# A change to a kernel

A Trainium2 kernel in Tile. Each change is traced through the code before it is run; then its result is given, and at the end why.

## The inputs

From the reference program:

~~~python
D_MODEL = 2048
BATCH = 1
SEQ = 256
DEPTH = 2
HEAD_DIM = 128
ROPE_THETA = 10000.0
NORM_EPS = 1e-6
D_FF = 4 * D_MODEL
N_MIX_HEADS = D_MODEL // HEAD_DIM
MOBA_HEADS = N_MIX_HEADS // 2
MOBA_BLOCK = 256
MOBA_TOPK = 3
SWA_HEADS = N_MIX_HEADS - MOBA_HEADS
SWA_KV_HEADS = 2
SWA_WINDOW = 128
FOX_HEADS = N_MIX_HEADS // 2
FOX_Q_BLOCK = 128
NSA_HEADS = N_MIX_HEADS - FOX_HEADS
NSA_KV_HEADS = 2
NSA_CMP_LEN = 32
NSA_CMP_STRIDE = 16
NSA_SLC_BLOCK = 64
NSA_SLC_TOPK = 16
NSA_WINDOW = 512
BAND_BLOCK = 128
Q_CHUNK = 64
NEG_INF = -1e30
N_EVEN = (DEPTH + 1) // 2
N_ODD = DEPTH // 2
EVEN_WIDTHS = (MOBA_HEADS * HEAD_DIM,) * 3 + (SWA_HEADS * HEAD_DIM, SWA_KV_HEADS * HEAD_DIM, SWA_KV_HEADS * HEAD_DIM)
ODD_WIDTHS = ((FOX_HEADS * HEAD_DIM,) * 3 + (FOX_HEADS, NSA_HEADS * HEAD_DIM)
              + (NSA_KV_HEADS * HEAD_DIM,) * 6 + (NSA_HEADS * 3,))
EVEN_IN = sum(EVEN_WIDTHS)
ODD_IN = sum(ODD_WIDTHS)
MIX_OUT = N_MIX_HEADS * HEAD_DIM
def setup_inputs(seed: int = 0) -> dict:
    key = jax.random.key(seed)
    ks = jax.random.split(key, 21)
    nrm = lambda k, shape, scale: jax.random.normal(k, shape, jnp.float32) * scale
    L, hd = NSA_CMP_LEN, HEAD_DIM
    return {
        'x': nrm(ks[0], (BATCH, SEQ, D_MODEL), 1.0),
        'c': nrm(ks[1], (BATCH, D_MODEL), 1.0),
        'norm_mix_g': 1.0 + nrm(ks[2], (DEPTH, D_MODEL), 0.02),
        'norm_mlp_g': 1.0 + nrm(ks[3], (DEPTH, D_MODEL), 0.02),
        'ada_w': nrm(ks[4], (DEPTH, D_MODEL, 6 * D_MODEL), 0.5 * D_MODEL ** -0.5),
        'ada_b': nrm(ks[5], (DEPTH, 6 * D_MODEL), 0.02),
        'mlp_up': nrm(ks[6], (DEPTH, D_MODEL, D_FF), D_MODEL ** -0.5),
        'mlp_down': nrm(ks[7], (DEPTH, D_FF, D_MODEL), D_FF ** -0.5),
        'even_w_in': nrm(ks[8], (N_EVEN, D_MODEL, EVEN_IN), D_MODEL ** -0.5),
        'even_sinks': nrm(ks[9], (N_EVEN, SWA_HEADS), 0.5),
        'even_w_out': nrm(ks[10], (N_EVEN, MIX_OUT, D_MODEL), MIX_OUT ** -0.5),
        'odd_w_in': nrm(ks[11], (N_ODD, D_MODEL, ODD_IN), D_MODEL ** -0.5),
        'fox_forget_b': 3.0 + nrm(ks[12], (N_ODD, FOX_HEADS), 0.5),
        'nsa_k_pos': nrm(ks[13], (N_ODD, L, hd), 0.1),
        'nsa_k_w1': nrm(ks[14], (N_ODD, L * hd, hd), (L * hd) ** -0.5),
        'nsa_k_w2': nrm(ks[15], (N_ODD, hd, hd), hd ** -0.5),
        'nsa_v_pos': nrm(ks[16], (N_ODD, L, hd), 0.1),
        'nsa_v_w1': nrm(ks[17], (N_ODD, L * hd, hd), (L * hd) ** -0.5),
        'nsa_v_w2': nrm(ks[18], (N_ODD, hd, hd), hd ** -0.5),
        'odd_w_out': nrm(ks[19], (N_ODD, MIX_OUT, D_MODEL), MIX_OUT ** -0.5),
        'final_norm_g': 1.0 + nrm(ks[20], (D_MODEL,), 0.02),
    }
def setup_inputs(seed=0):
    import zlib
    import numpy as np
    out = dict(_drawn_inputs(seed))
    spreads = {}
    factors = {'norm_mix_g': 8.0,
     'norm_mlp_g': 4.517,
     'even_sinks': 8.0,
     'fox_forget_b': 4.374,
     'nsa_k_pos': 26.855,
     'nsa_k_w1': 4.583,
     'nsa_k_w2': 4.388,
     'nsa_v_pos': 61.896,
     'final_norm_g': 8.14}
    for name, (base, spread) in spreads.items():
        noise = np.random.default_rng([zlib.crc32(name.encode()), seed]).standard_normal(out[name].shape)
        drawn = base * np.exp(spread * noise) if base else spread * noise
        out[name] = __import__('jax').numpy.asarray(drawn.astype(out[name].dtype))
    for name, factor in factors.items():
        out[name] = (out[name] * factor).astype(out[name].dtype)
    return out
~~~

## The kernel

This version passes the check below. Parts that the changes do not touch are left out, as marked.

~~~python
import math
from collections import deque
from contextlib import ExitStack, nullcontext
import numpy as np
import concourse.bacc as _bacc
import concourse.bass as bass
import concourse.tile as tile
from concourse import mybir
from concourse import mybir as _mybir
from concourse.bass_utils import run_bass_kernel_spmd
F32 = mybir.dt.float32
F32R = mybir.dt.float32r
AF = mybir.ActivationFunctionType
ALU = mybir.AluOpType
AX = mybir.AxisListType
PSUM = bass.MemoryType.PSUM
D = 2048
S = 256
KT = D // 128
HD = 128
DFF = 4 * D
SCALE = HD ** -0.5
EPS = 1e-6
NEG = -1e30
C_COS, C_SX, C_MASK, C_CMP, C_RV, C_TRI, C_ID = 0, 256, 512, 1152, 1182, 1183, 1567
C_SEL = 1695
C_TOT = 1727
KS = 2
K2C = 2
NBIG = 32
NW = 4
NS = 4
SC1_T = "1101"
SH1_T = "1100"
G1_T = "1111"
SC2_T = "0000"
SH2_T = "0101"
G2_T = "0100"
R_K1 = 1.0
R_K1B = 1.6
R_OUT = 0.7
R_K2 = 0.9
R_M0 = 0.6
R_ODD = 0.2
R_ODD2 = 1.0
R_M1 = 2.2
L1_T = "000000"
RELU_A = True
GATE = True
NORM_A = False
def _constants():
    c = np.zeros((128, C_TOT), np.float32)
    inv = (np.float32(1.0) / (np.float32(10000.0) ** (np.arange(0, HD, 2, dtype=np.float32) / np.float32(HD)))).astype(np.float32)
    ang = (np.arange(S, dtype=np.float32)[:, None] * inv[None, :]).astype(np.float32)
    cos, sin = np.cos(ang).T.astype(np.float32), np.sin(ang).T.astype(np.float32)
    c[:64, C_COS:C_COS + S] = cos
# ... lines 57 to 59 left out
    i = np.arange(128)
    tri = np.where(i[None, :] <= i[:, None], 0.0, NEG).astype(np.float32)
    band = np.where(i[None, :] > i[:, None], 0.0, NEG).astype(np.float32)
    c[:, C_MASK:C_MASK + 128] = tri
    c[:, C_MASK + 256:C_MASK + 384] = tri
# ... lines 65 to 67 left out
    for qt in range(2):
        ok = (16 * n[None, :] + 31) <= (qt * 128 + i)[:, None]
        c[:, C_CMP + 15 * qt:C_CMP + 15 * qt + 15] = np.where(ok, 0.0, NEG)
    c[:, C_RV] = (i >= 31)
    up = (i[:, None] <= i[None, :]).astype(np.float32)
    c[:, C_TRI:C_TRI + 128] = up
    c[:, C_TRI + 128:C_TRI + 256] = 1.0
    c[:, C_TRI + 256:C_TRI + 384] = up
    c[:, C_ID:C_ID + 128] = np.eye(128, dtype=np.float32)
    c[:, C_SEL:C_SEL + 32] = np.tile(np.eye(32, dtype=np.float32), (4, 1))
    return c
def build(tc, consts, x, c, norm_mix_g, norm_mlp_g, ada_w, ada_b, mlp_up, mlp_down, even_w_in, even_sinks,
# ... lines 80 to 82 left out
    V, A, T, G, SP = nc.vector, nc.scalar, nc.tensor, nc.gpsimd, nc.sync
    ctx = ExitStack()
    with ctx:
        def pool(name, **kw):
            return ctx.enter_context(tc.tile_pool(name=name, **kw))
        const = pool("const", bufs=1)
        wst = pool("wst", bufs=NS)
        whp = pool("whp", bufs=NW)
        wlp = pool("wlp", bufs=NW)
        big = pool("big", bufs=NBIG)
        att = pool("att", bufs=1)
        wrk = pool("wrk", bufs=2)
        tmp = pool("tmp", bufs=4)
        sml = pool("sml", bufs=4)
        psm = pool("psm", bufs=4, space=PSUM)
        psa = pool("psa", bufs=2, space=PSUM)
        psx = pool("psx", bufs=1, space=PSUM)
        cst = const.tile([128, C_TOT], F32, name="cst")
        cos, sx = cst[:, C_COS:C_COS + S], cst[:, C_SX:C_SX + S]
        mask = cst[:, C_MASK:C_MASK + 640]
        ident = cst[:, C_ID:C_ID + 128]
        ones = cst[:, C_TRI + 128:C_TRI + 256]
        xT = const.tile([128, KT, S], F32, name="xT")
        xs = const.tile([128, KT, 2 * S], F32R, name="xs")
        colA = const.tile([128, 80], F32, name="colA")
        adab = const.tile([128, 192], F32, name="adab")
        mod = const.tile([128, 12, KT], F32, name="mod")
        cond = const.tile([128, KT], F32, name="cond")
        sinkb = const.tile([128, 8], F32, name="sinkb")
        sacc = const.tile([128, S], F32, name="sacc")
        Rs = sacc
        def aux(shape=(128, 512)):
            return psx.tile(list(shape), F32, tag="aux", name="aux")
        def bank():
            return psa.tile([128, 512], F32, tag="bank", name="bank")
        def t256(shape=(128, S)):
            return tmp.tile(list(shape), F32, tag="t", name="t")
        def pair():
            return tmp.tile([128, 2, S], F32, tag="t2", name="t2", bufs=2)
        def u_tile():
            return big.tile([128, 2, S], F32, tag="b", name="u")
        def s32(shape=(128, 32)):
            return sml.tile(list(shape), F32, tag="s", name="s", bufs=5)
        last = []
        def square_add(kt, first):
            if first:
                A.activation(sacc, xT[:, kt, :], AF.Square)
            else:
                s = t256()
                A.activation(s, xT[:, kt, :], AF.Square)
                if kt == KT - 1:
                    last.append(s)
                else:
                    V.tensor_tensor(sacc, sacc, s, op=ALU.add)
        crow = big.tile([16, 128], F32, tag="b", name="crow")
        rows = big.tile([96, 3, 128], F32, tag="b", name="rows")
        A.dma_start(crow, c.rearrange("o (k p) -> (o k) p", p=128))
        SP.dma_start(cst[:, C_TRI:C_TOT], consts[:, C_TRI:C_TOT])
        xtok = [wst.tile([128, D], F32, tag="w", name="xtok") for _ in range(2)]
        for j in range(2):
            SP.dma_start(xtok[j], x[0, 128 * j:128 * j + 128, :])
        A.dma_start(rows[0:32, 0, :], norm_mix_g.rearrange("l (k p) -> (l k) p", p=128))
        A.dma_start(rows[32:64, 0, :], norm_mlp_g.rearrange("l (k p) -> (l k) p", p=128))
        A.dma_start(rows[64:80, 0, :], final_norm_g.rearrange("(k p) -> k p", p=128))
        for l in range(2):
            A.dma_start(rows[:, 1 + l, :], ada_b[l].rearrange("(k p) -> k p", p=128))
        A.dma_start(cst[:, 0:C_TRI], consts[:, 0:C_TRI])
        srow = att.tile([1, 8], F32, tag="srow", name="srow")
        A.dma_start(srow, even_sinks)
        fb = const.tile([8, 1], F32, name="fb")
        A.dma_start(fb, fox_forget_b.rearrange("o h -> h o"))
        ps = aux()
        T.transpose(ps[:, 0:16], crow, ident[0:16, 0:16])
        th = s32()
        A.activation(th[:, 0:KT], ps[:, 0:16], AF.Tanh, scale=0.5)
        V.tensor_scalar(th[:, 0:KT], th[:, 0:KT], 1.0, 0.5, op0=ALU.add, op1=ALU.mult)
        V.tensor_tensor(cond, th[:, 0:KT], ps[:, 0:16], op=ALU.mult)
        for k2 in range(KT // 2):
            ps = aux((128, 2, S))
            for kk in range(2):
                for j in range(2):
                    T.transpose(ps[:, kk, 128 * j:128 * j + 128], xtok[j][:, 128 * (2 * k2 + kk):128 * (2 * k2 + kk) + 128], ident)
            A.activation(xT[:, 2 * k2:2 * k2 + 2, :], ps, AF.Copy)
            for kk in range(2):
                square_add(2 * k2 + kk, k2 + kk == 0)
        ps = aux()
        T.transpose(ps[:, 0:80], rows[0:80, 0, :], ident[0:80, 0:80])
        V.tensor_copy(colA, ps[:, 0:80])
        for l in range(2):
            ps = aux()
            T.transpose(ps[:, 0:96], rows[:, 1 + l, :], ident[0:96, 0:96])
            V.tensor_copy(adab[:, 96 * l:96 * l + 96], ps[:, 0:96])
        ps = aux()
        T.matmul(ps[:, 0:8], ones[0:1, :], srow, start=True, stop=True)
        V.tensor_copy(sinkb, ps[:, 0:8])
        gate = {}
        def after(e):
            return tc.issue_after(gate[e]) if e in gate else nullcontext()
        def ada(l, s, c0, cw, tensor):
            kn = D // cw
            if tensor:
                row = psx.tile([128, 512], F32, tag="row", name="row")
            else:
                acc = wrk.tile([128, 1024], F32, tag="acc", name="acc")[:, 0:cw]
            for t in range(KT // kn):
                w = wst.tile([128, kn, cw], F32, tag="w", name="wa")
                SP.dma_start(w, ada_w[l, 128 * kn * t:128 * kn * (t + 1), D * s + c0:D * s + c0 + cw].rearrange("(k p) n -> p k n", p=128))
                for i in range(kn):
                    k = kn * t + i
                    hold = after("V")
                    if tensor:
                        T.matmul(row[32 * i:32 * i + 32, :], cond[:, k:k + 1].to_broadcast([128, 32]), w[:, i, :], start=t == 0, stop=t == KT // kn - 1,
                                 tile_position=(0, 32 * i))
                    elif k == 0:
                        with hold:
                            V.tensor_scalar(acc, w[:, i, :], cond[:, 0:1], None, op0=ALU.mult)
                    else:
                        with hold:
                            V.scalar_tensor_tensor(acc, w[:, i, :], cond[:, k:k + 1], acc, op0=ALU.mult, op1=ALU.add)
                if t == KT // kn - 1:
                    n = cw // 128
                    red = s32()
                    if tensor:
                        acc = wrk.tile([128, 1024], F32, tag="acc", name="acc")[:, 0:512]
                        A.activation(acc, row, AF.Copy)
                    for b in range(n // 4):
                        ps = aux((128, 4, 128))
                        for i in range(4):
                            T.transpose(ps[:, i, :], acc[:, 512 * b + 128 * i:512 * b + 128 * i + 128], ident)
                        src = ps.rearrange("p a (j q) -> p a j q", q=32)[:, :, :, 0] if tensor else ps
                        V.tensor_reduce(red[:, 4 * b:4 * b + 4], src, AX.X, ALU.add)
                    k0 = c0 // 128
                    m = mod[:, 6 * l + s, k0:k0 + n]
                    a0 = 96 * l + 16 * s + k0
                    V.tensor_tensor(m, red[:, 0:n], adab[:, a0:a0 + n], op=ALU.add)
                    if s in (1, 4):
                        g0 = (0 if s == 1 else 32) + 16 * l + k0
                        V.scalar_tensor_tensor(m, m, 1.0, colA[:, g0:g0 + n], op0=ALU.add, op1=ALU.mult)
                yield t == KT // kn - 1
        fill = deque()
        credit = [0.0]
        rate = [0.0]
        def queue(l, s, tensor, part=None):
            cw = 512 if tensor or part is not None else 1024
            for c0 in range(0, D, cw) if part is None else (512 * part,):
                fill.append(((l, s), ada(l, s, c0, cw, tensor)))
        def pump():
            while fill:
                if next(fill[0][1]):
                    fill.popleft()
                return
        def tick():
            credit[0] += rate[0]
            while credit[0] >= 1.0:
                credit[0] -= 1.0
                pump()
        def need(left, *keys):
            while sum(k in keys for k, _ in fill) > left:
                pump()
        def load(W, r0, kn, c0, ncol):
            w = wst.tile([128, kn, ncol], F32, tag="w", name="w")
            SP.dma_start(w, W[r0:r0 + 128 * kn, c0:c0 + ncol].rearrange("(k p) n -> p k n", p=128))
            parts = []
            for g in range(0, kn, KS):
                wh = whp.tile([128, KS, ncol], F32R, tag="wh", name="wh")
                wl = wlp.tile([128, KS, ncol], F32R, tag="wl", name="wl")
                with after("A"):
                    A.activation(wh, w[:, g:g + KS, :], AF.Copy)
                with after("V"):
                    V.tensor_tensor(wl, w[:, g:g + KS, :], wh.bitcast(F32), op=ALU.subtract)
                parts.extend((wh[:, k, :], wl[:, k, :]) for k in range(KS))
            return parts
        def mm_tile():
            return psm.tile([128, 512], F32, tag="mm", name="mm")
        def mm_T(P, ws, c0, m, rhs, first, last):
            for k, (wh, wl) in enumerate(ws):
                f, e = first and k == 0, last and k == len(ws) - 1
                T.matmul(P[0:m, 0:512], wh[:, c0:c0 + m], rhs[k], start=f, stop=False)
                T.matmul(P[0:m, 0:256], wl[:, c0:c0 + m], rhs[k][:, 0:256], start=False, stop=e)
        def mm_1(P, ws, c0, rhs, first, last):
            for k, (wh, wl) in enumerate(ws):
                f, e = first and k == 0, last and k == len(ws) - 1
                hi, lo = rhs[k][:, 0:256], rhs[k][:, 256:512]
                for i, (a, b) in enumerate(((wh, hi), (wh, lo), (wl, hi))):
                    T.matmul(P[:, 0:256], a[:, c0:c0 + 128], b, start=f and i == 0, stop=e and i == 2)
        def mm_V(Ps, ws, c0, n, k0, first, last):
            for j in range(2):
                for k, (wh, wl) in enumerate(ws):
                    f, e = first and k == 0, last and k == len(ws) - 1
                    hi = xs[:, k0 + k, 128 * j:128 * j + 128]
                    lo = xs[:, k0 + k, S + 128 * j:S + 128 * j + 128]
                    T.matmul(Ps[j][:, 0:n], hi, wh[:, c0:c0 + n], start=f, stop=False)
                    T.matmul(Ps[j][:, 0:n], hi, wl[:, c0:c0 + n], start=False, stop=False)
                    T.matmul(Ps[j][:, 0:n], lo, wh[:, c0:c0 + n], start=False, stop=e)
        def xs_rhs(k0, n=4):
            return [xs[:, k0 + k, :] for k in range(n)]
        def proj(W, c0, outs):
            Ps = []
            off = 0
            for kind, n, ev in outs:
                Ps.append((off, [mm_tile() for _ in range(n // 128 if kind == "T" else 2)]))
                off += n
            for g in range(4):
                ws = load(W, 512 * g, 4, c0, off)
                if hgen:
                    ia, iv = hgen.popleft()()
                    if g == 0 and GATE:
                        gate.update(A=ia.ins, V=iv.ins)
                tick()
                for (kind, n, ev), (o, P) in zip(outs, Ps):
                    if kind == "T":
                        for mt in range(n // 128):
                            mm_T(P[mt], ws, o + 128 * mt, 128, xs_rhs(4 * g), g == 0, g == 3)
                            if g == 3:
                                ev(mt, P[mt])
                    else:
                        mm_V(P, ws, o, n, 4 * g, g == 0, g == 3)
                        if g == 3:
                            for j in range(2):
                                ev(j, P[j])
            gate.clear()
        def kproj(W, g, c0, outs):
            ws = load(W, 512 * g, 4, c0, 512)
            tick()
            for o, kind, dst in outs:
                P = mm_tile()
                for h in range(2):
                    for k, (wh, wl) in enumerate(ws):
                        if kind == "T":
                            hi, lo = xs[:, 4 * g + k, 0:S], xs[:, 4 * g + k, S:2 * S]
                            c = o + 128 * h
                            tri3 = ((wh[:, c:c + 128], hi), (wh[:, c:c + 128], lo), (wl[:, c:c + 128], hi))
                            d = P[:, 256 * h:256 * h + 256]
                        else:
                            j, n, c = (h, 256, o) if kind == "V2" else (kind, 256, o + 256 * h)
                            hi = xs[:, 4 * g + k, 128 * j:128 * j + 128]
                            lo = xs[:, 4 * g + k, S + 128 * j:S + 128 * j + 128]
                            tri3 = ((hi, wh[:, c:c + n]), (hi, wl[:, c:c + n]), (lo, wh[:, c:c + n]))
                            d = P[:, 256 * h:256 * h + 256]
                        for i, (a, b) in enumerate(tri3):
                            T.matmul(d, a, b, start=k == 0 and i == 0, stop=k == 3 and i == 2)
                d = dst.rearrange("p a b -> p (a b)")
                if g == 0:
                    A.activation(d, P, AF.Copy)
                else:
                    V.tensor_tensor(d, P, d, op=ALU.add)
        def join(P, dst, n=128):
            s = t256()
            A.activation(s[0:n], P[0:n, 256:512], AF.Copy)
            V.tensor_tensor(dst, P[0:n, 0:256], s[0:n], op=ALU.add)
        def rope(dst, u):
            t2 = pair()
            sxb, cosb = sx.unsqueeze(1).to_broadcast([128, 2, S]), cos.unsqueeze(1).to_broadcast([128, 2, S])
            A.activation(t2[0:64], u[64:128], AF.Copy)
            A.activation(t2[64:128], u[0:64], AF.Copy)
            V.tensor_tensor(t2, t2, sxb, op=ALU.mult)
            V.tensor_tensor(u, u, cosb, op=ALU.mult)
            V.tensor_tensor(dst, u, t2, op=ALU.add)
        def split_to(dst, src):
            A.activation(dst[:, 0:S], src, AF.Copy)
            V.tensor_tensor(dst[:, S:2 * S], src, dst[:, 0:S].bitcast(F32), op=ALU.subtract)
        def hs_early(n):
            ts = [hs_tile() for _ in range(n)]
            for t in ts:
                G.memset(t[:, 0:1].bitcast(F32), 0.0)
            return ts
        def hs_tile():
            return big.tile([128, 2 * S], F32R, tag="b", name="hs")
        def st32():
            return att.tile([128, 32], F32, tag="st", name="st", bufs=4)
        def rstd(ss):
            v, r = s32(), s32()
            V.tensor_scalar(v[:, 0:2], ss, 1.0 / D, EPS, op0=ALU.mult, op1=ALU.add)
            V.memset(v[:, 2:4], -0.5)
            G.tensor_tensor(r[:, 0:2], v[:, 0:2], v[:, 2:4], op=ALU.pow)
            return r
        def sumsq():
            ps = aux()
            sq = last.pop()
            for j in range(2):
                T.matmul(ps[:, j:j + 1], sacc[:, 128 * j:128 * j + 128], ones[:, 0:1], start=True, stop=False)
                T.matmul(ps[:, j:j + 1], sq[:, 128 * j:128 * j + 128], ones[:, 0:1], start=False, stop=True)
            return ps[:, 0:2]
        def norm_scale(ss, keep=True):
            r = rstd(ss)
            R = aux()
            dg = t256()
            for j in range(2):
                V.tensor_scalar(dg[:, 128 * j:128 * j + 128], ident, r[:, j:j + 1], None, op0=ALU.mult)
            T.matmul(R[:, 0:S], ones, dg, start=True, stop=True)
            if keep:
                A.activation(Rs, R[:, 0:S], AF.Copy)
            return R[:, 0:S]
        def make_h(l, sh, sc, R, ks=range(KT)):
            for k in ks:
                t = t256()
                b = mod[:, 6 * l + sh, k:k + 1]
                V.scalar_tensor_tensor(t, xT[:, k, :], mod[:, 6 * l + sc, k:k + 1], R, op0=ALU.mult, op1=ALU.mult)
                ia = A.activation(xs[:, k, 0:S], t, AF.Identity, bias=b)
                iv = V.scalar_tensor_tensor(xs[:, k, S:2 * S], t, b, xs[:, k, 0:S].bitcast(F32), op0=ALU.add, op1=ALU.subtract)
            return ia, iv
        hgen = deque()
        def lazy_h(l, sh, sc, R):
            for g in range(4):
                hgen.append(lambda g=g: make_h(l, sh, sc, R, range(4 * g, 4 * g + 4)))
        ot = []
        def residual(l, s, sq, final=False):
            def ev(mt, P, blk, one):
                kt = 4 * blk + mt
                g = mod[:, 6 * l + s, kt:kt + 1]
                V.scalar_tensor_tensor(xT[:, kt, :], P[:, 0:256], g, xT[:, kt, :], op0=ALU.mult, op1=ALU.add)
                if not one:
                    V.scalar_tensor_tensor(xT[:, kt, :], P[:, 256:512], g, xT[:, kt, :], op0=ALU.mult, op1=ALU.add)
                if sq:
                    square_add(kt, kt == 0)
                if final:
                    xg = t256()
                    V.tensor_scalar(xg, xT[:, kt, :], colA[:, 64 + kt:65 + kt], None, op0=ALU.mult)
                    if not ot:
                        ot.extend(hst_out())
                    ps = bank()
                    for j in range(2):
                        T.transpose(ps[:, 128 * j:128 * j + 128], xg[:, 128 * j:128 * j + 128], ident)
                    for j in range(2):
                        A.activation(ot[j][kt // 4][:, 128 * (kt % 4):128 * (kt % 4) + 128], ps[:, 128 * j:128 * j + 128], AF.Copy)
            return ev
        def hst_out():
            return [[u_tile().rearrange("p a c -> p (a c)") for _ in range(4)] for _ in range(2)]
        def down(W, row0, tiles, order, ev, one=True):
            for blk in range(4):
                P = [mm_tile() for _ in range(4)]
# ... lines 414 to 424 left out
        def hidden(tiles, u):
            h = hs_tile()
            split_to(h, u)
            tiles.append(h)
        def partial(l, ys, ch):
            def ev(mt, P, blk, one):
                kt = 4 * blk + mt
                if ch == 0 and kt % 2 == 0:
                    ys.append(u_tile())
                y = ys[kt // 2][:, kt % 2, :]
                if ch == 0:
                    A.activation(y, P[:, 0:256], AF.Copy)
                else:
                    V.tensor_tensor(y, P[:, 0:256], y, op=ALU.add)
                V.tensor_tensor(y, P[:, 256:512], y, op=ALU.add)
                if ch == 2:
                    V.scalar_tensor_tensor(xT[:, kt, :], y, mod[:, 6 * l + 5, kt:kt + 1], xT[:, kt, :], op0=ALU.mult, op1=ALU.add)
            return ev
        def mlp(l, first=0, us=None):
            ys = []
            for ch in range(first, 4):
# ... lines 446 to 456 left out
                    def ev(mt, P):
                        u = t256()
                        join(P, u)
                        V.scalar_tensor_tensor(u, u, 0.0, u, op0=ALU.max, op1=ALU.mult)
                        hidden(tiles, u)
# ... lines 462 to 466 left out
        def p_tile():
            return att.tile([128, 416], F32, tag="p", name="p", bufs=3)
        def scores(q, k, k0=0):
            sc = bank()
            T.matmul(sc[:, 0:128], q[:, 0:128], k[:, k0:k0 + 128], start=True, stop=True)
            T.matmul(sc[:, 128:384], q[:, 128:256], k[:, k0:k0 + 256], start=True, stop=True)
            return sc
        def smax(p, sc, m, segs):
            for i, (o, n, mk, scl, init) in enumerate(segs):
                V.tensor_tensor_reduce(p[:, o:o + n], sc[:, o:o + n], mk, scl, init, ALU.add, ALU.max, m[:, i:i + 1])
        def spexp(p, m, den, segs):
            for i, (o, n) in enumerate(segs):
                A.activation(p[:, o:o + n], p[:, o:o + n], AF.Exp, bias=m[:, i:i + 1], accum_out=den[:, i:i + 1])
        def pT(p, pt):
            for b in range(3):
                T.transpose(pt[:, 128 * b:128 * b + 128], p[:, 128 * b:128 * b + 128], ident)
            s = att.tile([128, 384], F32, tag="pt", name="pt", bufs=2)
            A.activation(s, pt[:, 0:384], AF.Copy)
            return s
        def causal_head(h, q, k, v, mk0, mk1, scl=SCALE, sink=None):
            sc = scores(q, k)
            p, st = p_tile(), st32()
            init = NEG if sink is None else sink
            smax(p, sc, st, [(0, 128, mk0, scl, init), (128, 256, mk1, scl, init)])
            V.tensor_scalar(st[:, 2:4], st[:, 0:2], -1.0, None, op0=ALU.mult)
            spexp(p, st[:, 2:4], st[:, 4:6], [(0, 128), (128, 256)])
            if sink is not None:
                for i in range(2):
                    A.activation(st[:, 8 + i:9 + i], sink, AF.Exp, bias=st[:, 2 + i:3 + i])
                V.tensor_tensor(st[:, 4:6], st[:, 4:6], st[:, 8:10], op=ALU.add)
            V.reciprocal(st[:, 6:8], st[:, 4:6])
            V.tensor_scalar(p[:, 0:128], p[:, 0:128], st[:, 6:7], None, op0=ALU.mult)
            if NORM_A:
                A.activation(p[:, 128:384], p[:, 128:384], AF.Copy, scale=st[:, 7:8])
            else:
                V.tensor_scalar(p[:, 128:384], p[:, 128:384], st[:, 7:8], None, op0=ALU.mult)
            pt = pT(p, sc)
            o = sc
            T.matmul(o[:, 0:256], v[0], pt[:, 0:256], start=True, stop=False)
            T.matmul(o[:, 128:256], v[1], pt[:, 256:384], start=False, stop=True)
            split_to(h, o[:, 0:256])
        def copy_v(dst):
            def ev(j, P):
                n = dst.shape[2]
                A.activation(dst[:, j, :], P[:, 0:n], AF.Copy)
            return ev
        def even():
            W = even_w_in[0]
            o = [None] * 16
            kb, vb = u_tile(), u_tile()
            qb = [[u_tile() for _ in range(2)] for _ in range(2)]
            qa, ka, va = [], [], []
            for b in range(2):
                for z in (qa, ka, va):
                    z.append([u_tile() for _ in range(2)])
            def swa(b):
                for i in range(4):
                    h = 4 * b + i
                    v = [vb[:, j, 128 * b:128 * b + 128] for j in range(2)]
                    o[8 + h] = hs_tile()
                    causal_head(o[8 + h], qb[b][i // 2][:, i % 2, :], kb[:, b, :], v, mask[:, 0:128], mask[:, 384:640],
                                           sink=sinkb[:, h:h + 1])
            def moba(b):
                for i in range(4):
                    v = [va[b][j].rearrange("p a c -> p (a c)")[:, 128 * i:128 * i + 128] for j in range(2)]
                    o[4 * b + i] = hs_tile()
                    causal_head(o[4 * b + i], qa[b][i // 2][:, i % 2, :], ka[b][i // 2][:, i % 2, :], v,
                                               mask[:, 0:128], mask[:, 128:384])
            for g in range(4):
                need(3 - g, (0, 0))
                make_h(0, 0, 1, Rs, range(4 * g, 4 * g + 4))
                rate[0] = R_K1 if g < 3 else R_K1B
                kproj(W, g, 4096, [(0, "T", kb), (256, "V2", vb)])
                if g == 3:
                    rope(kb, kb)
                for b in range(2):
                    kproj(W, g, 3072 + 512 * b, [(256 * i, "T", qb[b][i]) for i in range(2)])
                    if g == 3:
                        for i in range(2):
                            rope(qb[b][i], qb[b][i])
                        swa(b)
                for b in range(2):
                    kproj(W, g, 512 * b, [(256 * i, "T", qa[b][i]) for i in range(2)])
                    kproj(W, g, 1024 + 512 * b, [(256 * i, "T", ka[b][i]) for i in range(2)])
                    if g == 3:
                        for i in range(2):
                            rope(qa[b][i], qa[b][i])
                            rope(ka[b][i], ka[b][i])
                    kproj(W, g, 2048 + 512 * b, [(0, j, va[b][j]) for j in range(2)])
                    if g == 3:
                        moba(b)
            return o
        def up_streamed(l, R):
            us = [u_tile() for _ in range(8 * K2C)]
            for g in range(4):
                need(3 - g, (l, 3))
                ia, iv = make_h(l, 3, 4, Rs if g else R, range(4 * g, 4 * g + 4))
                for b in range(4 * K2C):
                    if g == 0 and b == 2 and GATE:
                        gate.update(A=ia.ins, V=iv.ins)
                    kproj(mlp_up[l], g, 512 * b, [(256 * i, "T", us[2 * b + i]) for i in range(2)])
                gate.clear()
            return us
        def compress(a, pos, w1, w2):
            prow = att.tile([32, 128], F32, tag="prow", name="prow")
            SP.dma_start(prow, pos)
            w2s = att.tile([128, 128], F32, tag="w2", name="w2", bufs=2)
            SP.dma_start(w2s, w2)
            ps = aux()
            T.transpose(ps[:, 0:32], prow, ident[0:32, 0:32])
            pc = s32()
            V.tensor_copy(pc, ps[:, 0:32])
            av = a.rearrange("p h (b l) -> p l h b", l=16)
            y = bank()
            for half in range(2):
                X = u_tile().rearrange("p a c -> p (a c)").rearrange("p (l m) -> p l m", m=32)
                V.memset(X[:, :, 30:32], 0.0)
                V.tensor_tensor(X[:, :, 0:30].rearrange("p l (h n) -> p l h n", n=15), av[:, :, :, half:half + 15],
                                pc[:, 16 * half:16 * half + 16].unsqueeze(2).unsqueeze(3).to_broadcast([128, 16, 2, 15]), op=ALU.add)
                w = wst.tile([128, 16, 128], F32, tag="w", name="w1")
                SP.dma_start(w, w1[2048 * half:2048 * half + 2048, :].rearrange("(l p) m -> p l m", p=128))
# ... lines 588 to 591 left out
        def gelu_sum(y):
# ... lines 593 to 603 left out
            gt = att.tile([128, 32], F32, tag="gt", name="gt", bufs=2)
            V.tensor_scalar(gt, q, 0.5, None, op0=ALU.mult)
            return gt
        def odd():
            W = odd_w_in[0]
# ... lines 609 to 611 left out
            kx = att.tile([128, 2, 15 + S], F32, tag="kx", name="kx")
            def to_pair(dst):
                return lambda mt, P: join(P, dst[mt // 2][:, mt % 2, :])
            proj(W, 4104, [("T", 512, to_pair([kc, vc]))])
            rope(kc, kc)
            P = mm_tile()
            wf = wst.tile([128, KT, 32], F32, tag="w", name="wf")
            SP.dma_start(wf[:, :, 0:8], W[:, 3072:3080].rearrange("(k p) n -> p k n", p=128))
            SP.dma_start(wf[:, :, 8:32], W[:, 5640:5664].rearrange("(k p) n -> p k n", p=128))
            wfh = whp.tile([128, KT, 32], F32R, tag="wh", name="wfh")
            wfl = wlp.tile([128, KT, 32], F32R, tag="wl", name="wfl")
# ... lines 623 to 631 left out
            ft = const.tile([128, 2, 32], F32, name="ft")
            V.tensor_copy(ft, ps[:, :, 0:32])
            gate = const.tile([128, 2, 24], F32, name="gate")
            A.activation(gate, ft[:, :, 8:32], AF.Tanh, scale=0.5)
            V.tensor_scalar(gate, gate, 1.0, 0.5, op0=ALU.add, op1=ALU.mult)
            lf = const.tile([128, 2, 8], F32, name="lf")
            la, lz = const.tile([128, 2, 8], F32, name="la"), const.tile([128, 2, 8], F32, name="lz")
            lq = const.tile([128, 2, 8], F32, name="lq")
# ... lines 640 to 656 left out
            cum = const.tile([128, 2, 8], F32, name="cum")
# ... lines 658 to 673 left out
            vcm = const.tile([15, 2, 128], F32, name="vcm")
# ... lines 675 to 681 left out
            def nsa_head(hh, q, h):
# ... lines 683 to 711 left out
                pas, pbs = [att.tile([128, 384], F32, tag="pt", name="pt", bufs=2) for _ in range(2)]
                pcs = att.tile([15, 256], F32, tag="pc", name="pc")
# ... lines 714 to 729 left out
            def fox_bias(h):
                nb = t256()
                for j in range(2):
                    V.tensor_scalar(nb[:, 128 * j:128 * j + 128], ones, lf[:, j, h:h + 1], -1.0, op0=ALU.mult, op1=ALU.mult)
                ps = aux()
                T.matmul(ps[:, 0:256], nb[:, 0:128], tri[:, 0:256], start=True, stop=False)
                T.matmul(ps[:, 128:256], nb[:, 128:256], tri[:, 256:384], start=False, stop=True)
                mh = att.tile([128, 384], F32, tag="mh", name="mh", bufs=1)
                V.scalar_tensor_tensor(mh[:, 0:128], ps[:, 0:128], cum[:, 0, h:h + 1], mask[:, 0:128], op0=ALU.add, op1=ALU.add)
                V.scalar_tensor_tensor(mh[:, 128:384], ps[:, 0:256], cum[:, 1, h:h + 1], mask[:, 128:384], op0=ALU.add, op1=ALU.add)
                return mh
            for b in range(2):
                q = [u_tile() for _ in range(2)]
                proj(W, 512 * b, [("T", 512, to_pair(q))])
                for i in range(2):
                    V.tensor_scalar(q[i], q[i], SCALE, None, op0=ALU.mult)
                k = [u_tile() for _ in range(2)]
                proj(W, 1024 + 512 * b, [("T", 512, to_pair(k))])
                v = [u_tile() for _ in range(2)]
                proj(W, 2048 + 512 * b, [("V", 512, lambda j, P: A.activation(v[j].rearrange("p a c -> p (a c)"), P, AF.Copy))])
                o[4 * b:4 * b + 4] = hs_early(4)
                for i in range(4):
                    mh = fox_bias(4 * b + i)
                    vv = [v[j].rearrange("p a c -> p (a c)")[:, 128 * i:128 * i + 128] for j in range(2)]
                    causal_head(o[4 * b + i], q[i // 2][:, i % 2, :], k[i // 2][:, i % 2, :], vv, mh[:, 0:128], mh[:, 128:384], scl=1.0)
            return o
        norm_scale(sumsq())
        for g in range(4):
            queue(0, 1, SC1_T[g] == "1", g)
            queue(0, 0, SH1_T[g] == "1", g)
        for g in range(4):
            queue(0, 2, G1_T[g] == "1", g)
        for g in range(4):
            queue(0, 4, SC2_T[g] == "1", g)
            queue(0, 3, SH2_T[g] == "1", g)
        for g in range(4):
            queue(0, 5, G2_T[g] == "1", g)
        for i, sec in enumerate((1, 0, 2, 4, 3, 5)):
            queue(1, sec, L1_T[i] == "1")
        o = even()
        rate[0] = R_OUT
        need(0, (0, 2))
        down(even_w_out[0], 0, o, (2, 3, 0, 1), residual(0, 2, True))
        R = norm_scale(sumsq())
        rate[0] = R_K2
        us = up_streamed(0, R)
        rate[0] = R_M0
        mlp(0, 0, us)
        need(0, (1, 0))
        lazy_h(1, 0, 1, norm_scale(sumsq(), False))
        rate[0] = R_ODD
        o = odd()
        need(0, (1, 2))
        down(odd_w_out[0], 0, o, (2, 3, 0, 1), residual(1, 2, True))
        need(0, (1, 3))
        lazy_h(1, 3, 4, norm_scale(sumsq(), False))
        rate[0] = R_M1
        mlp(1)
        r = rstd(sumsq())
        for b in range(4):
            for j in range(2):
                V.tensor_scalar(ot[j][b], ot[j][b], r[:, j:j + 1], None, op0=ALU.mult)
                SP.dma_start(out[0, 128 * j:128 * j + 128, 512 * b:512 * b + 512], ot[j][b])
_INS = ["x", "c", "norm_mix_g", "norm_mlp_g", "ada_w", "ada_b", "mlp_up", "mlp_down", "even_w_in", "even_sinks",
        "even_w_out", "odd_w_in", "fox_forget_b", "nsa_k_pos", "nsa_k_w1", "nsa_k_w2", "nsa_v_pos", "nsa_v_w1",
        "nsa_v_w2", "odd_w_out", "final_norm_g"]
_OUTS = [((1, S, D), "float32")]
def kernel(**inputs):
# ... lines 798 to 802 left out
    for name, a in arrays.items():
        args.append(nc.dram_tensor(name, a.shape, _mybir.dt.from_np(a.dtype), kind="ExternalInput").ap())
    for i, (shape, dt) in enumerate(_OUTS):
        args.append(nc.dram_tensor(f"out_{i}_dram", shape, _mybir.dt.from_np(np.dtype(dt)), kind="ExternalOutput").ap())
# ... lines 807 to 811 left out
~~~

## The check

Each version is built for the chip and then run in the instruction-level simulator with its race detector on. The run must end, and the outputs must be finite and agree with the reference within bounds. A version can fail by a data race, a semaphore race, a deadlock, NaN or inf, wrong values, a read of memory that it has not written, or a refusal by the build. The simulator fills memory that was never written with NaN and refuses most reads of bytes that still belong to an earlier tile. Tile gives a tile its slot at its first write; tiles of one tag take their slots in the order in which the code first writes them, while other ready work may be reordered; a deadlock over slots is found when the kernel is built.

## Change 1, to the kernel above

~~~diff
--- before.py
+++ after.py
@@ -30,21 +30,19 @@
 NBIG = 32
 NW = 4
 NS = 4
-SC1_T = "1101"
-SH1_T = "1100"
+K1_GROUPS = ((0, 2), (2, 2), (4, 4), (8, 4), (12, 4))
+K1_T = (True, True, False, False, False)
 G1_T = "1111"
 SC2_T = "0000"
 SH2_T = "0101"
 G2_T = "0100"
-R_K1 = 1.0
-R_K1B = 1.6
+R_K1 = (0.9, 1.0, 1.0, 1.0, 1.6)
 R_OUT = 0.7
 R_K2 = 0.9
 R_M0 = 0.6
 R_ODD = 0.2
 R_ODD2 = 1.0
 R_M1 = 2.2
-L1_T = "000000"
 RELU_A = True
 GATE = True
 NORM_A = False
@@ -137,56 +135,70 @@
         crow = big.tile([16, 128], F32, tag="b", name="crow")
         rows = big.tile([96, 3, 128], F32, tag="b", name="rows")
         A.dma_start(crow, c.rearrange("o (k p) -> (o k) p", p=128))
-        SP.dma_start(cst[:, C_TRI:C_TOT], consts[:, C_TRI:C_TOT])
-        xtok = [wst.tile([128, D], F32, tag="w", name="xtok") for _ in range(2)]
-        for j in range(2):
-            SP.dma_start(xtok[j], x[0, 128 * j:128 * j + 128, :])
+        SP.dma_start(cst[:, C_ID:C_TOT], consts[:, C_ID:C_TOT])
+        xtok = [[None] * 4 for _ in range(2)]
+        for q in range(4):
+            for j in range(2):
+                xtok[j][q] = big.tile([128, 512], F32, tag="b", name="xtok")
+                SP.dma_start(xtok[j][q], x[0, 128 * j:128 * j + 128, 512 * q:512 * q + 512])
         A.dma_start(rows[0:32, 0, :], norm_mix_g.rearrange("l (k p) -> (l k) p", p=128))
         A.dma_start(rows[32:64, 0, :], norm_mlp_g.rearrange("l (k p) -> (l k) p", p=128))
         A.dma_start(rows[64:80, 0, :], final_norm_g.rearrange("(k p) -> k p", p=128))
         for l in range(2):
             A.dma_start(rows[:, 1 + l, :], ada_b[l].rearrange("(k p) -> k p", p=128))
-        A.dma_start(cst[:, 0:C_TRI], consts[:, 0:C_TRI])
-        srow = att.tile([1, 8], F32, tag="srow", name="srow")
-        A.dma_start(srow, even_sinks)
-        fb = const.tile([8, 1], F32, name="fb")
-        A.dma_start(fb, fox_forget_b.rearrange("o h -> h o"))
         ps = aux()
         T.transpose(ps[:, 0:16], crow, ident[0:16, 0:16])
         th = s32()
         A.activation(th[:, 0:KT], ps[:, 0:16], AF.Tanh, scale=0.5)
         V.tensor_scalar(th[:, 0:KT], th[:, 0:KT], 1.0, 0.5, op0=ALU.add, op1=ALU.mult)
         V.tensor_tensor(cond, th[:, 0:KT], ps[:, 0:16], op=ALU.mult)
-        for k2 in range(KT // 2):
-            ps = aux((128, 2, S))
-            for kk in range(2):
-                for j in range(2):
-                    T.transpose(ps[:, kk, 128 * j:128 * j + 128], xtok[j][:, 128 * (2 * k2 + kk):128 * (2 * k2 + kk) + 128], ident)
-            A.activation(xT[:, 2 * k2:2 * k2 + 2, :], ps, AF.Copy)
-            for kk in range(2):
-                square_add(2 * k2 + kk, k2 + kk == 0)
-        ps = aux()
-        T.transpose(ps[:, 0:80], rows[0:80, 0, :], ident[0:80, 0:80])
-        V.tensor_copy(colA, ps[:, 0:80])
-        for l in range(2):
+        ssq = s32()
+        for q in range(4):
+            for j in range(2):
+                junk = wrk.tile([128, 1024], F32, tag="acc", name="junk")
+                A.activation(junk[:, 0:512], xtok[j][q], AF.Square, accum_out=ssq[:, 4 * j + q:4 * j + q + 1])
+            for h in range(2):
+                ps = psm.tile([128, 2, S], F32, tag="mm", name="xps")
+                k0 = 4 * q + 2 * h
+                for kk in range(2):
+                    for j in range(2):
+                        T.transpose(ps[:, kk, 128 * j:128 * j + 128], xtok[j][q][:, 128 * (2 * h + kk):128 * (2 * h + kk) + 128], ident)
+                V.tensor_copy(xT[:, k0:k0 + 2, :], ps)
+        ss0 = s32()
+        V.tensor_reduce(ss0[:, 0:2], ssq[:, 0:8].rearrange("p (j q) -> p j q", q=4), AX.X, ALU.add)
+        def late_vectors():
             ps = aux()
-            T.transpose(ps[:, 0:96], rows[:, 1 + l, :], ident[0:96, 0:96])
-            V.tensor_copy(adab[:, 96 * l:96 * l + 96], ps[:, 0:96])
-        ps = aux()
-        T.matmul(ps[:, 0:8], ones[0:1, :], srow, start=True, stop=True)
-        V.tensor_copy(sinkb, ps[:, 0:8])
+            T.transpose(ps[:, 0:80], rows[0:80, 0, :], ident[0:80, 0:80])
+            V.tensor_copy(colA, ps[:, 0:80])
+            for l in range(2):
+                ps = aux()
+                T.transpose(ps[:, 0:96], rows[:, 1 + l, :], ident[0:96, 0:96])
+                V.tensor_copy(adab[:, 96 * l:96 * l + 96], ps[:, 0:96])
+        fb = const.tile([8, 1], F32, name="fb")
+        def later_vectors():
+            A.dma_start(cst[:, 0:C_ID], consts[:, 0:C_ID])
+            srow = att.tile([1, 8], F32, tag="srow", name="srow")
+            A.dma_start(srow, even_sinks)
+            A.dma_start(fb, fox_forget_b.rearrange("o h -> h o"))
+            return srow
+        def sinks(srow):
+            ps = aux()
+            T.matmul(ps[:, 0:8], ones[0:1, :], srow, start=True, stop=True)
+            V.tensor_copy(sinkb, ps[:, 0:8])
         gate = {}
         def after(e):
             return tc.issue_after(gate[e]) if e in gate else nullcontext()
-        def ada(l, s, c0, cw, tensor):
-            kn = D // cw
+        def ada(l, secs, c0, cw, tensor):
+            cols = cw * len(secs)
+            kn = D // cols
             if tensor:
                 row = psx.tile([128, 512], F32, tag="row", name="row")
             else:
-                acc = wrk.tile([128, 1024], F32, tag="acc", name="acc")[:, 0:cw]
+                acc = wrk.tile([128, 1024], F32, tag="acc", name="acc")[:, 0:cols]
             for t in range(KT // kn):
-                w = wst.tile([128, kn, cw], F32, tag="w", name="wa")
-                SP.dma_start(w, ada_w[l, 128 * kn * t:128 * kn * (t + 1), D * s + c0:D * s + c0 + cw].rearrange("(k p) n -> p k n", p=128))
+                w = wst.tile([128, kn, cols], F32, tag="w", name="wa")
+                for z, s in enumerate(secs):
+                    SP.dma_start(w[:, :, cw * z:cw * z + cw], ada_w[l, 128 * kn * t:128 * kn * (t + 1), D * s + c0:D * s + c0 + cw].rearrange("(k p) n -> p k n", p=128))
                 for i in range(kn):
                     k = kn * t + i
                     hold = after("V")
@@ -200,7 +212,7 @@
                         with hold:
                             V.scalar_tensor_tensor(acc, w[:, i, :], cond[:, k:k + 1], acc, op0=ALU.mult, op1=ALU.add)
                 if t == KT // kn - 1:
-                    n = cw // 128
+                    n = cols // 128
                     red = s32()
                     if tensor:
                         acc = wrk.tile([128, 1024], F32, tag="acc", name="acc")[:, 0:512]
@@ -211,21 +223,20 @@
                             T.transpose(ps[:, i, :], acc[:, 512 * b + 128 * i:512 * b + 128 * i + 128], ident)
                         src = ps.rearrange("p a (j q) -> p a j q", q=32)[:, :, :, 0] if tensor else ps
                         V.tensor_reduce(red[:, 4 * b:4 * b + 4], src, AX.X, ALU.add)
-                    k0 = c0 // 128
-                    m = mod[:, 6 * l + s, k0:k0 + n]
-                    a0 = 96 * l + 16 * s + k0
-                    V.tensor_tensor(m, red[:, 0:n], adab[:, a0:a0 + n], op=ALU.add)
-                    if s in (1, 4):
-                        g0 = (0 if s == 1 else 32) + 16 * l + k0
-                        V.scalar_tensor_tensor(m, m, 1.0, colA[:, g0:g0 + n], op0=ALU.add, op1=ALU.mult)
+                    k0, n = c0 // 128, cw // 128
+                    for z, s in enumerate(secs):
+                        m = mod[:, 6 * l + s, k0:k0 + n]
+                        a0 = 96 * l + 16 * s + k0
+                        V.tensor_tensor(m, red[:, n * z:n * z + n], adab[:, a0:a0 + n], op=ALU.add)
+                        if s in (1, 4):
+                            g0 = (0 if s == 1 else 32) + 16 * l + k0
+                            V.scalar_tensor_tensor(m, m, 1.0, colA[:, g0:g0 + n], op0=ALU.add, op1=ALU.mult)
                 yield t == KT // kn - 1
         fill = deque()
         credit = [0.0]
         rate = [0.0]
-        def queue(l, s, tensor, part=None):
-            cw = 512 if tensor or part is not None else 1024
-            for c0 in range(0, D, cw) if part is None else (512 * part,):
-                fill.append(((l, s), ada(l, s, c0, cw, tensor)))
+        def queue(l, secs, tensor, c0, cw):
+            fill.append(((l, secs[0]), ada(l, secs, c0, cw, tensor)))
         def pump():
             while fill:
                 if next(fill[0][1]):
@@ -301,26 +312,27 @@
                             for j in range(2):
                                 ev(j, P[j])
             gate.clear()
-        def kproj(W, g, c0, outs):
-            ws = load(W, 512 * g, 4, c0, 512)
+        def kproj(W, g, c0, outs, k0=None, kn=4):
+            k0 = 4 * g if k0 is None else k0
+            ws = load(W, 128 * k0, kn, c0, 512)
             tick()
             for o, kind, dst in outs:
                 P = mm_tile()
                 for h in range(2):
                     for k, (wh, wl) in enumerate(ws):
                         if kind == "T":
-                            hi, lo = xs[:, 4 * g + k, 0:S], xs[:, 4 * g + k, S:2 * S]
+                            hi, lo = xs[:, k0 + k, 0:S], xs[:, k0 + k, S:2 * S]
                             c = o + 128 * h
                             tri3 = ((wh[:, c:c + 128], hi), (wh[:, c:c + 128], lo), (wl[:, c:c + 128], hi))
                             d = P[:, 256 * h:256 * h + 256]
                         else:
                             j, n, c = (h, 256, o) if kind == "V2" else (kind, 256, o + 256 * h)
-                            hi = xs[:, 4 * g + k, 128 * j:128 * j + 128]
-                            lo = xs[:, 4 * g + k, S + 128 * j:S + 128 * j + 128]
+                            hi = xs[:, k0 + k, 128 * j:128 * j + 128]
+                            lo = xs[:, k0 + k, S + 128 * j:S + 128 * j + 128]
                             tri3 = ((hi, wh[:, c:c + n]), (hi, wl[:, c:c + n]), (lo, wh[:, c:c + n]))
                             d = P[:, 256 * h:256 * h + 256]
                         for i, (a, b) in enumerate(tri3):
-                            T.matmul(d, a, b, start=k == 0 and i == 0, stop=k == 3 and i == 2)
+                            T.matmul(d, a, b, start=k == 0 and i == 0, stop=k == kn - 1 and i == 2)
                 d = dst.rearrange("p a b -> p (a b)")
                 if g == 0:
                     A.activation(d, P, AF.Copy)
@@ -532,29 +544,32 @@
                     o[4 * b + i] = hs_tile()
                     causal_head(o[4 * b + i], qa[b][i // 2][:, i % 2, :], ka[b][i // 2][:, i % 2, :], v,
                                                mask[:, 0:128], mask[:, 128:384])
-            for g in range(4):
-                need(3 - g, (0, 0))
-                make_h(0, 0, 1, Rs, range(4 * g, 4 * g + 4))
-                rate[0] = R_K1 if g < 3 else R_K1B
-                kproj(W, g, 4096, [(0, "T", kb), (256, "V2", vb)])
-                if g == 3:
+            for g, (k0, kn) in enumerate(K1_GROUPS):
+                end = len(K1_GROUPS) - 1
+                need(end - g, (0, 1))
+                make_h(0, 0, 1, Rs, range(k0, k0 + kn))
+                rate[0] = R_K1[g]
+                kproj(W, g, 4096, [(0, "T", kb), (256, "V2", vb)], k0, kn)
+                if g == end:
                     rope(kb, kb)
                 for b in range(2):
-                    kproj(W, g, 3072 + 512 * b, [(256 * i, "T", qb[b][i]) for i in range(2)])
-                    if g == 3:
+                    kproj(W, g, 3072 + 512 * b, [(256 * i, "T", qb[b][i]) for i in range(2)], k0, kn)
+                    if g == end:
                         for i in range(2):
                             rope(qb[b][i], qb[b][i])
                         swa(b)
                 for b in range(2):
-                    kproj(W, g, 512 * b, [(256 * i, "T", qa[b][i]) for i in range(2)])
-                    kproj(W, g, 1024 + 512 * b, [(256 * i, "T", ka[b][i]) for i in range(2)])
-                    if g == 3:
+                    kproj(W, g, 512 * b, [(256 * i, "T", qa[b][i]) for i in range(2)], k0, kn)
+                    kproj(W, g, 1024 + 512 * b, [(256 * i, "T", ka[b][i]) for i in range(2)], k0, kn)
+                    if g == end:
                         for i in range(2):
                             rope(qa[b][i], qa[b][i])
                             rope(ka[b][i], ka[b][i])
-                    kproj(W, g, 2048 + 512 * b, [(0, j, va[b][j]) for j in range(2)])
-                    if g == 3:
+                    kproj(W, g, 2048 + 512 * b, [(0, j, va[b][j]) for j in range(2)], k0, kn)
+                    if g == end:
                         moba(b)
+                if g == 0:
+                    sinks(later_vectors())
             return o
         def up_streamed(l, R):
             us = [u_tile() for _ in range(8 * K2C)]
@@ -753,19 +768,24 @@
                     vv = [v[j].rearrange("p a c -> p (a c)")[:, 128 * i:128 * i + 128] for j in range(2)]
                     causal_head(o[4 * b + i], q[i // 2][:, i % 2, :], k[i // 2][:, i % 2, :], vv, mh[:, 0:128], mh[:, 128:384], scl=1.0)
             return o
-        norm_scale(sumsq())
+        norm_scale(ss0[:, 0:2])
+        for (k0, kn), tensor in zip(K1_GROUPS, K1_T):
+            if tensor or kn == 2:
+                for secs in ((1, 0),) if kn == 2 else ((1,), (0,)):
+                    queue(0, secs, tensor, 128 * k0, 512 // len(secs))
+            else:
+                queue(0, (1, 0), False, 128 * k0, 512)
+        late_vectors()
         for g in range(4):
-            queue(0, 1, SC1_T[g] == "1", g)
-            queue(0, 0, SH1_T[g] == "1", g)
+            queue(0, (2,), G1_T[g] == "1", 512 * g, 512)
         for g in range(4):
-            queue(0, 2, G1_T[g] == "1", g)
+            queue(0, (4,), SC2_T[g] == "1", 512 * g, 512)
+            queue(0, (3,), SH2_T[g] == "1", 512 * g, 512)
         for g in range(4):
-            queue(0, 4, SC2_T[g] == "1", g)
-            queue(0, 3, SH2_T[g] == "1", g)
-        for g in range(4):
-            queue(0, 5, G2_T[g] == "1", g)
+            queue(0, (5,), G2_T[g] == "1", 512 * g, 512)
         for i, sec in enumerate((1, 0, 2, 4, 3, 5)):
-            queue(1, sec, L1_T[i] == "1")
+            for c0 in (0, 1024):
+                queue(1, (sec,), False, c0, 1024)
         o = even()
         rate[0] = R_OUT
         need(0, (0, 2))
~~~

### Trace

1. The diff, in order.
 - Constants: `K1_GROUPS`, `K1_T` and a tuple `R_K1` replace `SC1_T`, `SH1_T`, `R_K1B` and `L1_T`.
 - Start: the early SP load of `cst` shrinks from `C_TRI:C_TOT` to `C_ID:C_TOT`. `xtok` becomes eight `[128, 512]` tiles of tag "b". The loads of `cst[:, 0:C_TRI]`, `srow` and `fb` leave this place.
 - Input statistics: ScalarE squares with `accum_out` into `ssq` (tag "s") and junk of tag "acc". Transposes go to `psm` tag "mm", are copied to `xT`, then `tensor_reduce` fills `ss0`.
 - `late_vectors`, `later_vectors` and `sinks` hold the moved `colA`/`adab`, `cst[:, 0:C_ID]`/`srow`/`fb` and `sinkb` work.
 - `ada` takes several sections side by side; `queue` takes `secs`, `c0`, `cw`.
 - `kproj` takes `k0` and `kn`.
 - `even` loops over five groups, and calls `sinks(later_vectors())` at the end of the first.
 - Main sequence: `norm_scale(ss0[:, 0:2])`, new queue calls, `late_vectors()`.

2. Constants: is a removed name still read? `SC1_T`, `SH1_T` and `L1_T` were read only in the replaced queue calls, and `R_K1B` only in the replaced `even` loop. `R_K1[g]` has five entries for g = 0..4. No printed reader is left.

3. Early constant load: which columns of `cst` exist, and who reads them? `C_TRI` is 1183, `C_ID` 1567, `C_TOT` 1727. The early load now writes columns 1567..1726, which are `ident` and the selection columns. `ident[0:16, 0:16]` for `crow` and `ident` for `xtok` lie inside that. But `ones = cst[:, C_TRI + 128:C_TRI + 256]` is columns 1311..1438, below 1567. The only other writer printed is `A.dma_start(cst[:, 0:C_ID], consts[:, 0:C_ID])` in `later_vectors`. Whether something reads `ones` before that call is followed in step 8.

4. Input tiles and statistics. Tag "b" has 32 slots; `crow`, `rows` and eight `xtok` take 10, each at most 2048 bytes per partition, the size of a `u_tile`. For q = 0, j = 0, ScalarE squares `xtok[0][0]` and puts its row sum in `ssq[:, 0:1]`; q = 3, j = 1 writes column 7. All eight columns are written. The view "p (j q)" with q = 4 reduces columns 0..3 to token half 0 and 4..7 to half 1, so `ss0[p, j]` is the sum for token 128*j + p. That matches the column layout `sumsq` gave. Transposes for q = 3, h = 1 use k0 = 14 and columns 256..511 of the quarter, so `xT` planes 14 and 15 come out; one `xps` fills one 2 KiB bank exactly. VectorE may read PSUM, so the copy is legal. `last` starts empty and no `sumsq` is called before `residual` refills it.

5. `ada` with sections. Group 0 queues `(1, 0)`, tensor, c0 = 0, cw = 256: cols = 512, kn = 4, four trips. Two DMAs fill columns 0..255 and 256..511 of each `w` plane, so `w[:, i, :]` is fully written. The reduction gives `red[:, 0:4]`; then n becomes 2, with section 1 taking `red[:, 0:2]` and section 0 `red[:, 2:4]`. Group 1 has k0 = 2. Groups 2 to 4 queue cw = 512: cols = 1024, kn = 2, eight trips, n = 8, then n = 4 with c0 = 512, 1024, 1536. The sections of `mod` are covered for k = 0..15. The `g0` column for section 1 is 0 + k0, as before. `colA` and `adab` are written by `late_vectors()`, called before any generator is pumped, so their reads follow in program order.

6. Queue keys. Five entries carry `(0, 1)`. `need(end - g, (0, 1))` leaves 4, 3, 2, 1, 0, so each group's scale and shift are ready before its `make_h`. Keys `(0, 2)`, `(0, 3)`, `(1, 0)`, `(1, 2)` and `(1, 3)` are still appended under those names. This place holds.

7. `kproj` and the loop. For g = 0, k0 = 0, kn = 2: `load(W, 0, 2, c0, 512)` gives one part group and two pairs; `stop` falls on k = 1. g = 4 has k0 = 12, kn = 4, `stop` on k = 3. The planes 0-1, 2-3, 4-7, 8-11 and 12-15 cover 16. The copy happens only at g = 0, the add after. `cos`, `sx`, `mask` and `sinkb` are first read at g = 4, after `later_vectors` at the end of g = 0, and `fb` is also loaded then. Those moved reads are covered.

8. Back to `ones`. The main sequence begins with `norm_scale(ss0[:, 0:2])`. Inside, `r = rstd(ss)` and `dg` are built from `ss0` and `ident`, both written. Then comes `T.matmul(R[:, 0:S], ones, dg, start=True, stop=True)`. Its stationary operand is `cst` columns 1311..1438. `o = even()` is reached only later, and `later_vectors` only after its first group. Could scheduling move the constant DMA ahead? The matmul's read is traced before the DMA's write of the same tile, so Tile's tracked dependency is write after read, which puts the DMA behind the matmul. Could an earlier write exist? `cst` is written nowhere else in the printed code, and `ones` is not redefined by the diff. So on every schedule the matmul contracts 128 rows of bytes never written, which the simulator fills with NaN.

9. Where it goes: R is copied to `Rs` with `keep=True`, and `make_h` multiplies every `xT` plane by `Rs` into `xs`, so all projections would inherit it. The later `norm_scale` calls come after the load and are sound. `sinks` also uses `ones[0:1, :]`, but directly after the load, which closes that one.

10. Weighing. Pools, queue keys, shapes and section indices hold. One fault is certain on every schedule and is met almost at the start: the first `norm_scale` reads `ones` before its columns are loaded. Its nature is a read of unwritten memory; a report as NaN on the way is the nearest alternative naming. The forecast is that the version fails at that matmul, as an unwritten read.

Verdict before the run: it reads memory that it has not written, or goes out of bounds (chance of passing: 3 in 100).

### Result

The version read memory that it had not written, or went out of bounds.

~~~text
RuntimeError: Attempt to read data for sbuf tensor cst_91 (id: 6) accessed memory that's uninitialized
~~~

## Trying a fix

Step 8 found it: `cst_91` is the tile `cst`, and the unwritten bytes are columns 1311 to 1438, `ones`, read by the first `norm_scale`. A memset supplies the value 1.0 there without enlarging the shortened early load.

~~~diff
--- before.py
+++ after.py
@@ -137,4 +137,5 @@
         A.dma_start(crow, c.rearrange("o (k p) -> (o k) p", p=128))
         SP.dma_start(cst[:, C_ID:C_TOT], consts[:, C_ID:C_TOT])
+        V.memset(ones, 1.0)
         xtok = [[None] * 4 for _ in range(2)]
         for q in range(4):
~~~

The memset fills all 128 partitions of `ones` before any reader. The later load of `cst[:, 0:C_ID]` writes the same 1.0 over it, and Tile orders that write behind the memset and the first matmul. No slot is added. The remaining risk is a second fault in the regrouped loop or in left-out lines of `mlp` that rely on queue order; the printed keys and tag counts hold. Chance of passing: 88 in 100.

The patched version passed the check.

The run bears out that `ones` had no write before its first read; the patched version was not run on a chip. The memset cures the fault, since the first matmul now contracts ones that were written. The change stays whole. It adds one VectorE write and leaves columns 1311 to 1438 written twice, because the late load of `cst[:, 0:C_ID]` covers them again. Loading those columns early and trimming the late load would also do.

## Why change 1 failed

The message reports a read of uninitialized SBUF, which the simulator refuses. By the code, the load that fills those bytes is traced after the read, so Tile can only order it behind the read. In the passing kernel `SP.dma_start(cst[:, C_TRI:C_TOT], consts[:, C_TRI:C_TOT])` at the start covered `ones`.

A chip would be harmed too (not run): by the code, whatever those SBUF bytes held would enter `Rs` and every `make_h` call in `even()`; the next `norm_scale` rewrites `Rs` after the load.

The trace in hindsight. Step 8 decided it, and it holds; step 3 raised the question. The result settles the doubt in step 10 between an unwritten read and NaN on the way: the read itself was refused. Step 8's claim that `cst` has no other writer covers only the printed code, and the message agrees with it.

To carry over. When a load of a packed constant tile is split or deferred, list each named view with its column range, and check that a load or another write of those columns comes in the code before the first instruction reading that view, including readers inside helpers called earlier such as `norm_scale`.
